# A change to a kernel

A Trainium2 kernel in raw Bass. Each change is traced through the code before it is run; then its result is given, and at the end why.

## The inputs

From the reference program:

~~~python
D_MODEL = 1024
BATCH = 1
SEQ = 128
DEPTH = 1
DEC_BATCH = 1
DEC_SEQ = 1024
PAST_LEN = 128
GRID_W = 64
CHUNK = 128
EPS = 1e-6
SSD_HEADS = 8
SSD_HEADDIM = 64
SSD_WIDTH = SSD_HEADS * SSD_HEADDIM
SSD_GROUPS = 2
SSD_STATE = 128
SSD_CONV = 5
XBC_DIM = SSD_WIDTH + 2 * SSD_GROUPS * SSD_STATE
RET_HEADS = 8
RET_KDIM = 64
RET_VDIM = 64
RET_QK_WIDTH = RET_HEADS * RET_KDIM
RET_V_WIDTH = RET_HEADS * RET_VDIM
ROPE_BASE = 10000.0
MIX_WIDTH = SSD_WIDTH + RET_V_WIDTH
PROJ_WIDTH = SSD_WIDTH + XBC_DIM + 2 * SSD_HEADS + 2 * RET_QK_WIDTH + 2 * RET_V_WIDTH
PEER_HEADS = 8
PEER_NKEYS = 128
PEER_EXPERTS = PEER_NKEYS * PEER_NKEYS
PEER_QDIM = 256
PEER_HALF = PEER_QDIM // 2
PEER_TOPK = 16
PEER_BLOCK = 128
kernel_name = 'hybrid_ssd_retention_peer_diffusion_step'
~~~

The reference program's inputs, by name, type and shape:

~~~text
x_prompt: float32 [1, 128, 1024]
x_sample: float32 [1, 1024, 1024]
state_ssd_fwd: float32 [1, 1, 8, 64, 128]
state_ssd_bwd: float32 [1, 1, 8, 64, 128]
state_ret_fwd: float32 [1, 1, 8, 64, 64]
state_ret_bwd: float32 [1, 1, 8, 64, 64]
c: float32 [1, 1024]
c_ctx: float32 [1024]
w_mod: float32 [1, 1024, 6144]
b_mod: float32 [1, 6144]
ln1_w: float32 [1, 1024]
w_in: float32 [1, 1024, 3600]
conv_w: float32 [1, 5, 1024]
conv_b: float32 [1, 1024]
dt_bias_f: float32 [1, 8]
dt_bias_b: float32 [1, 8]
a_log_f: float32 [1, 8]
a_log_b: float32 [1, 8]
d_skip: float32 [1, 8]
ssm_norm_w: float32 [1, 512]
ret_logit_f: float32 [1, 8]
ret_logit_b: float32 [1, 8]
ret_gn_w: float32 [1, 512]
ret_gn_b: float32 [1, 512]
w_out: float32 [1, 1024, 1024]
ln2_w: float32 [1, 1024]
peer_wq: float32 [1, 1024, 2048]
peer_keys: float32 [1, 8, 2, 128, 128]
peer_u: float32 [1, 16384, 1024]
peer_v: float32 [1, 16384, 1024]
lnf_w: float32 [1024]
~~~

## The kernel

This version passes the check below. Parts that the changes do not touch are left out, as marked.

~~~python
from contextlib import ExitStack
import numpy as np
import concourse.bass as bass
from concourse import mybir
F32 = mybir.dt.float32
F32R = mybir.dt.float32r
U32 = mybir.dt.uint32
BF16 = mybir.dt.bfloat16
ALU = mybir.AluOpType
ACT = mybir.ActivationFunctionType
AXX = mybir.AxisListType.X
UPTO = 99
P = 128
D = 1024
KD = D // P
NT = 9
T = NT * P
GT = 3
DENSE = NT - GT
TE = DENSE * P
# ... lines 21 to 30 left out
NKEY = 128
# ... lines 32 to 35 left out
class Chain:
    def __init__(self, eng, sem):
        self.eng, self.sem, self.base, self.n, self.per = eng, sem, 0, 0, None
    def step(self, n):
# ... lines 40 to 44 left out
        assert self.n == self.per
# ... lines 46 to 55 left out
def clear_sems(nc, sems):
    nums = sorted(s.num for s in sems)
    with nc.Block() as block:
        @block.gpsimd
        def _(pool):
            first = nums[0]
            for a, b in zip(nums, nums[1:] + [None]):
# ... lines 63 to 65 left out
def bcast_rows(row, n=P):
    return bass.AP(tensor=row.tensor, offset=row.offset, ap=[[0, n]] + list(row.ap)[-1:])
# ... lines 68 to 71 left out
        sb = lambda n, s, d=F32: ctx.enter_context(nc.sbuf_tensor(n, s, d))
        sems = []
        sem = lambda n: new_sem(nc, ctx, n, sems)
# ... lines 75 to 135 left out
def norm_transpose(nc, g, v):
    with ExitStack() as ctx:
        sb = lambda n, s, d=F32: ctx.enter_context(nc.sbuf_tensor(n, s, d))
        sems = []
        sem = lambda n: new_sem(nc, ctx, f"nt{v}_{n}", sems)
        xn = [sb(f"xn{v}{i}", [P, D]) for i in range(2)]
        junk = sb(f"ntjunk{v}", [P, D])
        ss = sb(f"ntss{v}", [P, NT])
# ... lines 144 to 163 left out
        def _(act):
            act.sem_inc(banks_free_a, 2)
            if v == 1:
                act.wait_ge(ms_ready, 1)
                act.activation(rs[:], ss[:], ACT.Sqrt).then_inc(root_done, 1)
            def body(t, s, seq):
                act.wait_ge(turned, t + 1)
                for k in range(H):
                    a = act.activation(g.hT[:, k, bass.ds(t * P, P)], g.ps[4 * s + k // 4][:, (k % 4) * P:(k % 4 + 1) * P],
# ... lines 173 to 176 left out
        def _(dve):
            own = Chain(dve, chain_sem)
            dve.sem_inc(banks_free_v, 2)
            if v == 1:
                for t in range(NT):
                    if t % 3 == 0:
                        dve.wait_ge(x_loaded[t // 3], 16)
                    own.link(dve.tensor_tensor_reduce(junk[:], g.X[:, t, :], g.X[:, t, :], 1.0, 0.0, ALU.mult, ALU.add,
                                                      ss[:, t:t + 1]))
                own.link(dve.tensor_scalar(ss[:], ss[:], 1.0 / D, EPS, ALU.mult, ALU.add))
# ... lines 187 to 189 left out
            def scale(t, s):
                dve.wait_ge(xn_free, t + 1)
                dve.tensor_scalar(xn[s][:], g.X[:, t, :], rs[:, bass.ds(t, 1)], None, ALU.mult).then_inc(xn_ready, 1)
            def evac(t, s, seq):
                dve.wait_ge(turned, t + 1)
                for k in range(H, KD):
                    a = dve.tensor_scalar(g.hT[:, k, bass.ds(t * P, P)], g.ps[4 * s + k // 4][:, (k % 4) * P:(k % 4 + 1) * P],
# ... lines 197 to 223 left out
def twin(nc, ctx, name, shape):
    off = nc.sbuf_base
    assert off % 32 == 0
    whole = ctx.enter_context(nc.sbuf_tensor(name, shape, F32))
    return whole, nc.alloc_sbuf_tensor_at(name + "_rest", shape, F32R, offset=off)
def project_in(nc, g):
    PAD = TAPS // 2
    WID = T + 4 * PAD
# ... lines 232 to 236 left out
    with ExitStack() as ctx:
        sb = lambda n, s, d=F32: ctx.enter_context(nc.sbuf_tensor(n, s, d))
        sems = []
        sem = lambda n: new_sem(nc, ctx, f"pi_{n}", sems)
        h_hi = sb("pi_h_hi", [P, KD, T], F32R)
        wx, wx_lo = zip(*(twin(nc, ctx, f"wx{i}", [P, KD, P]) for i in range(2)))
        wx_hi = [sb(f"wx_hi{i}", [P, KD, P], F32R) for i in range(2)]
        pre = [sb(f"pre{i}", [P, WID]) for i in range(2)]
        acc = [sb(f"acc{i}", [P, WID - 2 * PAD]) for i in range(2)]
        cv = [sb(f"cv{i}", [P, T]) for i in range(2)]
        cw, cb = sb("cw", [P, NB, TAPS]), sb("cb", [P, NB])
        wt, wt_lo = zip(*(twin(nc, ctx, f"wt{i}", [P, KD, TW]) for i in range(2)))
# ... lines 249 to 275 left out
        def _(pool):
# ... lines 277 to 285 left out
            with pool.Fori(0, NB // 2 - 1) as i:
                for s in range(2):
                    pool.wait_ge(block_done, i * 2 + s + 1)
                    pool.dma_start(wx[s][:], wv[:, :, bass.ds(i * (2 * P) + (2 + s) * P, P)]).then_inc(wx_loaded[s], 16)
# ... lines 290 to 293 left out
        def _(sp):
# ... lines 295 to 302 left out
            with sp.Fori(0, NB // 2) as i:
                for s in range(2):
                    sp.wait_ge(silu_done, i * 2 + s + 1)
                    sp.dma_start(g.xbc_d[bass.ds(i * (2 * P) + s * P, P), :], cv[s][:]).then_inc(cv_stored[s], 16)
# ... lines 307 to 362 left out
        def _(act):
# ... lines 364 to 387 left out
            def silu(n, s, i):
                act.wait_ge(conv_done, n + 1)
                act.wait_ge(cv_stored[s], i * 16 + 16)
                act.activation(cv[s][:, 0:P], acc[s][:, 0:P], ACT.Silu, bias=cb[:, bass.ds(n, 1)]).then_inc(chain_sem, 1)
                act.activation(cv[s][:, P:T], acc[s][:, LAT:LAT + T - P], ACT.Silu, bias=cb[:, bass.ds(n, 1)]).then_inc(chain_sem, 1)
# ... lines 393 to 419 left out
        def _(dve):
# ... lines 421 to 435 left out
            def conv(n, s):
# ... lines 437 to 439 left out
                for tap in range(TAPS):
                    w = cw[:, bass.ds(n, 1), tap]
                    x = pre[s][:, tap:tap + N]
                    if tap == 0:
                        z = dve.tensor_scalar(acc[s][:], x, w, None, ALU.mult)
                    else:
                        z = dve.scalar_tensor_tensor(acc[s][:], x, w, acc[s][:], ALU.mult, ALU.add)
# ... lines 447 to 481 left out
        sb = lambda n, s, d=F32: ctx.enter_context(nc.sbuf_tensor(n, s, d))
        sems = []
        sem = lambda n: new_sem(nc, ctx, f"dc_{n}", sems)
# ... lines 485 to 590 left out
def heads_bcast(ap):
    return ap.unsqueeze(2).broadcast_to([ap.shape[0], HEADS, HD])
# ... lines 593 to 597 left out
def chunk_terms(nc, g):
    QK, V = slice(0, 2 * W_), 2 * W_
    with ExitStack() as ctx:
        sb = lambda n, s, d=F32: ctx.enter_context(nc.sbuf_tensor(n, s, d))
        sems = []
        sem = lambda n: new_sem(nc, ctx, f"ch_{n}", sems)
# ... lines 604 to 613 left out
        (rot_ready, x_turned, q_turned, k_turned, xB_ready, qT_ready, kT_ready, seg_done, dec_ready, vw_ready, xwf_ready, xwb_ready,
         skip_ready, sr_done, Mr_ready, M_ready, bw_done, fw_done, state_ready, cf_copied, y_done, r_done, y_ready, r_ready, states_out, chain) = (
            sem(n) for n in ("rot", "xT", "qT", "kT", "xB", "qTr", "kTr", "seg", "dec", "vw", "xwf", "xwb", "skip", "sr", "Mr", "M",
# ... lines 617 to 753 left out
        def _(pe):
# ... lines 755 to 778 left out
            for n in range(NT):
# ... lines 780 to 793 left out
                def states(xw, vw, x_bank, r_bank):
# ... lines 795 to 797 left out
                    for h in range(HEADS):
                        cols = slice(h * HD, (h + 1) * HD)
                        mm = pe.matmul(g.ps[r_bank][0:HD, cols], rot[s][:, W_ + h * HD:W_ + (h + 1) * HD], vw[:, cols], start=True, stop=True)
# ... lines 801 to 817 left out
def mix_tokens(nc, g):
    with ExitStack() as ctx:
        sb = lambda n, s, d=F32: ctx.enter_context(nc.sbuf_tensor(n, s, d))
        pair = lambda n, s: [sb(f"{n}{i}", s) for i in range(2)]
        sems = []
        sem = lambda n: new_sem(nc, ctx, f"mx_{n}", sems)
# ... lines 824 to 841 left out
        (sr_copied, inter_done, inter_read, state_ready, gates_ready, scales_ready, ms_ready, root_done, ycat_ready, yT_done, yT_ready,
         out_done, mixed, states_out, chain, zeroed, mixchain) = (
            sem(n) for n in ("srcopied", "inter", "interread", "state", "gates", "scales", "ms", "root", "ycat", "yTd", "yTr",
# ... lines 845 to 902 left out
        def _(act):
            def gates(n):
                s = n % 2
                act.wait_ge(loaded[s], 96 * (n // 2 + 1))
                act.activation(zg[s][:], zg[s][:], ACT.Silu).then_inc(gates_ready, 1)
# ... lines 908 to 922 left out
            gates(0)
            gates(1)
            for n in range(NT):
# ... lines 926 to 937 left out
                if n + 2 < NT:
                    act.wait_ge(ycat_ready, n + 1)
                    gates(n + 2)
# ... lines 941 to 1110 left out
def score_lists(nc, g):
    CH = ((0, GT * P), (GT * P, GT * P + TE // 2), (GT * P + TE // 2, T))
    f = lambda ap: ap.bitcast(F32)
    with ExitStack() as ctx:
        sb = lambda n, s, d=F32: ctx.enter_context(nc.sbuf_tensor(n, s, d))
        sems = []
        sem = lambda n: new_sem(nc, ctx, f"sl_{n}", sems)
        hg_hi = nc.alloc_sbuf_tensor_at("hg_hi", [P, KD, GT * P], F32R, offset=g.big_at + 4 * 10112)
        hg_lo = nc.alloc_sbuf_tensor_at("hg_lo", [P, KD, GT * P], F32R, offset=g.hrow_at)
        w, w_lo = zip(*(twin(nc, ctx, f"wq{i}", [P, KD, P]) for i in range(2)))
        w_hi = [sb(f"wq_hi{i}", [P, KD, P], F32R) for i in range(2)]
        pad = sb("slpad", [P, 1])
        qT = [g.big[:, 4608 + i * T:4608 + (i + 1) * T] for i in range(2)]
        sc = [g.big[:, 4608 + 2 * T:4608 + 3 * T], g.late]
        keys = g.big[:, 8064:8064 + NL * NKEY].rearrange("p (h c) -> p h c", h=NL)
# ... lines 1126 to 1187 left out
            own = Chain(dve, chain)
            for k in range(KD):
                few, many = halves(k)
                dve.wait_ge(h_hi_ready, k + 1)
                dve.tensor_tensor(hg_lo[:, k, :], few, f(hg_hi[:, k, :]), ALU.subtract)
                dve.tensor_tensor(g.h_lo[:, k, :], many, f(g.h_hi[:, k, :]), ALU.subtract).then_inc(h_lo_ready, 1)
            for j in range(NL - 1):
                dve.wait_ge(s_copied, 3 * j + 3)
                top_rounds(dve, own.link, pad, lambda t: sc[j % 2][:, t * P:(t + 1) * P], lambda t: g.best[:, t, j, :],
                           lambda t: g.place[:, t, j * TOPK:(j + 1) * TOPK], NT)
                dve.sem_inc(searched, 1)
        @block.tensor
        def _(pe):
            def query(j):
                pe.wait_ge(w_lo_ready, j + 1)
                for c, (a, b) in enumerate(CH):
                    if j >= 2:
                        pe.wait_ge(q_copied, 3 * (j - 2) + c + 1)
                    for k in range(KD):
                        if j == 0 and c == 0:
                            pe.wait_ge(h_lo_ready, k + 1)
                        hi, lo = ((hg_hi[:, k, :], hg_lo[:, k, :]) if c == 0 else
                                  (g.h_hi[:, k, a - GT * P:b - GT * P], g.h_lo[:, k, a - GT * P:b - GT * P]))
                        for i, (x, h) in enumerate(((w_hi, hi), (w_hi, lo), (w_lo, hi))):
                            mm = pe.matmul(g.ps[3 * (j % 2) + c][:, 0:b - a], x[j % 2][:, k, :], h, start=(k == 0 and i == 0),
                                           stop=(k == KD - 1 and i == 2))
                    mm.then_inc(q_done, 1)
            def score(j):
                pe.wait_ge(q_copied, 3 * j + 3)
                for m in range(3):
                    if 3 * j + m >= 2:
                        pe.wait_ge(s_copied, 3 * j + m - 1)
                    for i in range(3):
                        t = 3 * m + i
                        mm = pe.matmul(g.ps[6 + (3 * j + m) % 2][:, i * P:(i + 1) * P], qT[j % 2][:, t * P:(t + 1) * P], keys[:, j, :],
                                       start=True, stop=True)
                    mm.then_inc(s_done, 1)
            query(0)
            pe.wait_ge(keys_in, 16)
            for j in range(1, NL):
                query(j)
                score(j - 1)
            score(NL - 1)
            pe.wait_ge(q_copied, 3 * NL)
            for q in range(GT):
                for i in range(2):
                    for k in range(4):
                        mm = pe.transpose(g.ps[2 * q + i][:, k * P:(k + 1) * P], g.hT[:, 4 * i + k, q * P:(q + 1) * P], g.ident[:])
                    mm.then_inc(turned, 1)
NE = NKEY
ROWS = tuple(range(0, 64, 16)) + tuple(range(64, 80, 4)) + tuple(range(80, 88))
NCAND = 88
H1 = 60
# ... lines 1241 to 1246 stand in the diff
CT = 32
CHUNKS = TE // CT
HALF = TE // 2
def slots_between(n, a, b, e):
    done = lambda x: n * min(max(x - a, 0), b - a) // (b - a)
    return range(done(e), done(e + 1))
def u_rows_by(e):
    return U1 + (GT * NSEL - U1) * min(max(e + 1 - H1, 0), H2 - H1) // (H2 - H1)
def row_slot(n):
    if n < U1:
        return n % RING1, n // RING1 + 1, n - RING1
    s, c = (n - U1) % RING2, (n - U1) // RING2
    if s < 8:
        return 8 + s, c + 1, n - RING2 if c else U1 - 1
    return s - 4, U1 // RING1 + c + 1, n - RING2 if c else U1 - 1
def hidden_and_gates(nc, g):
    G, R = 8, 2
    PAIRS, THREE = (H2 - H1) // 2, 3
    f = lambda ap: ap.bitcast(F32)
    with ExitStack() as ctx:
        sb = lambda n, s, d=F32: ctx.enter_context(nc.sbuf_tensor(n, s, d))
        sems = []
        sem = lambda n: new_sem(nc, ctx, f"hg_{n}", sems)
        psem = lambda n, k=2: [sem(f"{n}{i}") for i in range(k)]
        pair = lambda n, s, d=F32: [sb(f"{n}{i}", s, d) for i in range(2)]
        uw, u_hi, u_lo = g.uw, g.u_hi, g.u_lo
        so = pair("so", [P, HALF])
        sel3, iota, pad = sb("sel3", [P, 3, TE]), sb("iota", [P, P]), sb("hgpad", [P, 1])
        cand = g.big[:, 4608:4608 + HEADS * NCAND].rearrange("p (h c) -> p h c", h=HEADS)
        wide4, short4, ones = (cand[:, :, 0:64].rearrange("p h (a b) -> p h a b", a=4),
                               cand[:, :, 64:80].rearrange("p h (a b) -> p h a b", a=4), cand[:, :, 80:NCAND])
        half16 = lambda a, n: g.big[:, a:a + n // 2].bitcast(BF16)
        by_akh = lambda ap: ap.rearrange("p (a k h) -> p a k h", k=TOPK, h=HEADS)
        steps, same, hit, part = (by_akh(half16(a, n)) for a, n in ((5376, 2048), (6400, 2048), (7424, 2048), (8448, 1024)))
        placeb = half16(8960, 2 * P).rearrange("p (s a h) -> p s a h", s=2, a=TOPK)
        placed = half16(9088, P).rearrange("p (a h) -> p a h", a=TOPK)
        row_col = g.big[:, 9216:9248]
        top = g.big[:, 9472:9600].rearrange("p (h k) -> p h k", h=HEADS)
        posq = g.big[:, 13696:13696 + 3 * P].bitcast(U32).rearrange("p (c s) -> p c s", c=3)
        pos = posq[:, 0]
        posb = half16(14080, 3 * P).rearrange("p (c k h) -> p c k h", c=3, k=TOPK)
        colb = half16(14272, P).rearrange("p (k h) -> p k h", k=TOPK)
        tmpb = half16(14336, P).rearrange("p (k h) -> p k h", k=TOPK)
        idx = g.big[:, 9728:9728 + 2 * T].rearrange("p (t s k) -> p t s k", s=2, k=NSEL)
        topv = g.big[:, 9728 + 2 * T:9728 + 3 * T].rearrange("p (t k) -> p t k", t=NT)
        den = g.big[:, 9728 + 3 * T:9728 + 3 * T + NT * HEADS]
        first = g.big[:, 13312:13312 + GT * NSEL].rearrange("p (q k) -> p q k", q=GT)
        out = [g.big[:, i * P * CT:(i + 1) * P * CT] for i in range(2)]
        one, two = ([g.hT[:, 2 * i + s, 0:G * P].rearrange("p (g c) -> p g c", c=P) for s in range(R)] for i in range(2))
        rows = [g.hT[:, i, 0:D] for i in range(RING1)] + [g.big[:, 8192 + i * D:8192 + (i + 1) * D] for i in range(8)]
        small, u_loaded, so_stored = sem("small"), g.u_loaded, psem("so")
        u_hi_ready, u_lo_ready, s_done, act_done = g.u_hi_ready, g.u_lo_ready, sem("s"), sem("act")
        u_lo_mid = sem("ulomid")
        top_ready, exp_done, sel_ready, turned, sel_copied = sem("top"), sem("exp"), sem("sel"), sem("turned"), sem("selc")
        hot_ready, pair_ready, prod, copied, g_stored = sem("hot"), sem("pair"), sem("prod"), sem("copied"), psem("gst")
        picked, row_loaded, dots_done, gelu_done, added = sem("picked"), g.hg_rows, sem("dots"), sem("gelu"), sem("added")
        chain = sem("chain")
        over_a = lambda ap: ap.unsqueeze(1).broadcast_to([P, TOPK, TOPK, HEADS])
        over_k = lambda ap: ap.unsqueeze(2).broadcast_to([P, TOPK, TOPK, HEADS])
        ctx.callback(clear_sems, nc, sems)
        block = ctx.enter_context(nc.Block())
        @block.sync
        def _(sp):
            sp.dma_start(iota[:], g.iota_d).then_inc(small, 16)
            sp.dma_start(row_col, g.row_col_d).then_inc(small, 16)
            sp.sem_inc(so_stored[0], 16)
            sp.sem_inc(so_stored[1], 16)
            def store(e, b):
                sp.wait_ge(act_done, e * 2 + b + 1)
                sp.dma_start(g.s_d[bass.ds(e, 1), :, b * HALF:(b + 1) * HALF].rearrange("o p t -> p (o t)"), so[b][:]).then_inc(so_stored[b], 16)
# ... lines 1317 to 1322 stand in the diff
                                        (H2 // 2 - 1, NE // 2 - 2, u_lo_ready, 3 + H1 - H2)):
                with sp.Fori(j0, j1) as j:
                    for s in range(2):
                        for b in range(2):
                            store(j * 2 + s, b)
                        load(j * 2 + (s + 4), s, freed, j * 2 + (s + base))
# ... lines 1329 to 1334 stand in the diff
        def _(act):
            def split_u(e, s, j):
                act.wait_ge(u_loaded[s], j * 16 + 16)
                act.activation(u_hi[s][:], uw[s][:], ACT.Copy).then_inc(u_hi_ready, 1)
            def gelu_half(e, s, b):
                act.wait_ge(s_done, e * 2 + b + 1)
                act.wait_ge(so_stored[b], e * 16 + 16)
                act.activation(so[b][:], g.ps[4 + 2 * s + b][:, 0:HALF], ACT.Gelu_apprx_tanh).then_inc(act_done, 1)
            def gelu(e, s):
                gelu_half(e, s, 0)
                gelu_half(e, s, 1)
            def plain(e, s, j):
                gelu(e, s)
                split_u(e + 2, s, j + 1)
            act.sem_inc(copied, 2 * R)
            act.sem_inc(g_stored[0], 16)
            act.sem_inc(g_stored[1], 16)
            plain(0, 0, 0)
            plain(1, 1, 0)
            with act.Fori(1, H1 // 2 - 1) as j:
                plain(j * 2, 0, j)
                plain(j * 2 + 1, 1, j)
            act.wait_ge(top_ready, 1)
            act.activation(topv, topv, ACT.Exp).then_inc(exp_done, 1)
            plain(H1 - 2, 0, H1 // 2 - 1)
            plain(H1 - 1, 1, H1 // 2 - 1)
            for d in range(DENSE):
                act.wait_ge(turned, d + 1)
                act.activation(sel3[:, :, d * P:(d + 1) * P], g.ps[d % 4][:, 0:3 * P].rearrange("p (c t) -> p c t", c=3),
                               ACT.Copy).then_inc(sel_copied, 1)
            def evacuate(r):
                s, t = r // 4 % 2, r % 4 * G
                if r % 4 == 0:
                    act.wait_ge(g_stored[s], r // 8 * 16 + 16)
                for b in range(2):
                    act.wait_ge(prod, r * 2 + b + 1)
                    act.activation(out[s].rearrange("p (c t) -> p t c", t=CT)[:, t + b * (G // 2):t + (b + 1) * (G // 2), :],
                                   g.ps[2 * (r % 2) + b][:].rearrange("p (t c) -> p t c", c=P), ACT.Copy).then_inc(copied, 1)
                if r + R < TE // G:
                    put_gates(r + R, r % R)
            def store_gates(c):
                act.wait_ge(copied, 8 * (c + 1) + 2 * R)
                act.dma_start(g.gates_d[c].rearrange("p b t -> p (b t)"), out[c % 2]).then_inc(g_stored[c % 2], 16)
            def put_gates(r, s):
                act.wait_ge(hot_ready, r * 2 + 1)
                for q in range(G):
                    z = act.activation(one[s][:, q], one[s][:, q], ACT.Identity, scale=sel3[:, 2, r * G + q:r * G + q + 1])
                z.then_inc(pair_ready, 1)
            put_gates(0, 0)
            put_gates(1, 1)
            for e in range(H1, NE):
                for b in range(2):
                    i = (e - H1) % 2 * 2 + b
                    if e < H2 and i < THREE:
# ... lines 1389 to 1393 left out
                if e + 2 < NE:
# ... lines 1395 to 1398 left out
            for s in range(2):
                act.wait_ge(g_stored[s], 16 * (CHUNKS // 2 + 1))
        @block.gpsimd
        def _(pool):
            def gather(n):
# ... lines 1404 to 1414 left out
                pool.indirect_dma_start(rows[slot], None, table, bass.IndirectOffsetOnAxis(ap=g.pick[q][:, i:i + 1], axis=0)).then_inc(row_loaded[slot], 16)
# ... lines 1416 to 1418 left out
            for e in range(NE):
# ... lines 1420 to 1425 left out
                for n in slots_between(V1, H2 - 1, NE - 2, e):
                    gather(GT * NSEL + n)
                if e + 2 < H1 or H2 <= e + 2 < NE:
                    low(e + 2)
        @block.vector
        def _(dve):
            own = Chain(dve, chain)
            link = own.link
            def dot(n):
                slot, many, _ = row_slot(n)
                dve.wait_ge(row_loaded[slot], 16 * many)
# ... lines 1437 to 1491 left out
            assert n == U1
# ... lines 1493 to 1508 left out
            def group(r):
# ... lines 1510 to 1512 left out
                for i, hot in enumerate((one[s], two[s])):
# ... lines 1514 to 1523 left out
            assert n == GT * NSEL
# ... lines 1525 to 1527 left out
            for n in range(V1):
                q, i = n % GT, n // GT
                slot, many, _ = row_slot(GT * NSEL + n)
                dve.wait_ge(row_loaded[slot], 16 * many)
                if n < GT:
                    z = dve.tensor_scalar(g.hrow[:, q], rows[slot], g.dots[:, q, i:i + 1], None, ALU.mult)
                else:
                    dve.wait_ge(added, n - GT + 1)
                    z = dve.scalar_tensor_tensor(g.hrow[:, q], rows[slot], g.dots[:, q, i:i + 1], g.hrow[:, q], ALU.mult, ALU.add)
                z.then_inc(added, 1)
        @block.tensor
        def _(pe):
            def half(e, s, b, first=False, split=u_lo_ready, base=0):
                if b == 0:
                    pe.wait_ge(split, e + (base + 1))
                if not first:
                    pe.wait_ge(act_done, e * 2 + (b - 3))
                for k in range(KD):
                    for i, (u, h) in enumerate(((u_hi, g.h_hi), (u_hi, g.h_lo), (u_lo, g.h_hi))):
                        mm = pe.matmul(g.ps[4 + 2 * s + b][:, 0:HALF], u[s][:, k, :], h[:, k, b * HALF:(b + 1) * HALF],
                                       start=(k == 0 and i == 0), stop=(k == KD - 1 and i == 2))
                mm.then_inc(s_done, 1)
            def hidden(e, s, first=False, base=0):
                half(e, s, 0, first, u_lo_ready, base)
                half(e, s, 1, first)
            def product(r, q):
                pe.wait_ge(hot_ready, r * 2 + 2)
                pe.wait_ge(pair_ready, r + 1)
                for b in range(2):
                    pe.wait_ge(copied, r * 2 + b + 1)
                    for c in range(G // 2):
                        mm = pe.matmul(g.ps[2 * (q % 2) + b][:, c * P:(c + 1) * P], one[q % R][:, b * (G // 2) + c], two[q % R][:, b * (G // 2) + c],
                                       start=True, stop=True)
                    mm.then_inc(prod, 1)
            hidden(0, 0, True)
            hidden(1, 1, True)
            with pe.Fori(1, H1 // 2) as j:
                hidden(j * 2, 0)
                hidden(j * 2 + 1, 1)
            pe.wait_ge(sel_ready, 1)
            for d in range(DENSE):
                if d >= 4:
                    pe.wait_ge(sel_copied, d - 3)
                for c, x in enumerate((idx[:, GT + d, 0], idx[:, GT + d, 1], topv[:, GT + d])):
                    mm = pe.transpose(g.ps[d % 4][:, c * P:(c + 1) * P], x, g.ident[:])
                mm.then_inc(turned, 1)
            pe.wait_ge(sel_copied, DENSE)
            with pe.Fori(0, PAIRS // 2) as m:
                for k in range(4):
                    for b in range(2):
                        i = k % 2 * 2 + b
                        if i < THREE:
                            product(m * (2 * THREE) + (k // 2 * THREE + i), k // 2 * THREE + i)
                        half(m * 4 + (H1 + k), k % 2, b, False, u_lo_mid, -H1)
            with pe.Fori(H2 // 2, NE // 2) as j:
                hidden(j * 2, 0, False, H1 - H2)
                hidden(j * 2 + 1, 1, False, H1 - H2)
VO = GT * NSEL - V1
SHARE = (2, 3, 5, 2)
# ... lines 1587 to 1593 stand in the diff
        sb = lambda n, s, d=F32: ctx.enter_context(nc.sbuf_tensor(n, s, d))
# ... lines 1595 to 1610 stand in the diff
        ms_ready, root_done, chain, fin, stored = (sem(n) for n in ("ms", "root", "chain", "fin", "st"))
        ctx.callback(clear_sems, nc, sems)
        block = ctx.enter_context(nc.Block())
        tile_rows = lambda t: g.x1_d[t * P:(t + 1) * P, :]
        @block.sync
# ... lines 1616 to 1629 stand in the diff
                for i in range(2):
                    sp.wait_ge(a_ready, m * (2 * BL) + BL * (i - 1))
                    gates(m * 2 + i, i)
                    sp.wait_ge(bank_done, m * (4 * TR) + 2 * TR * (i - 1))
                    loads(m * 2 + i, i)
            for n in range(NT):
                sp.wait_ge(fin, n + 1)
                t = FINISH[n]
                sp.dma_start(g.y_all[t * P:(t + 1) * P, :], x[t]).then_inc(stored, 16)
            sp.wait_ge(stored, 16 * NT)
        @block.scalar
        def _(act):
            act.dma_start(g2[:], bcast_rows(g.mod_d[1, 5 * D:6 * D])).then_inc(g2_in, 16)
            def ready(e, s, m):
                act.wait_ge(v_loaded[s], m * 16 + 16)
                act.activation(v_hi[s][:], vw[s][:], ACT.Copy).then_inc(v_hi_ready, 1)
                act.wait_ge(a_ready, e + 1)
                act.activation(a_hi[s][:], a[s][:], ACT.Copy).then_inc(a_hi_ready, 1)
            def root(i):
                act.wait_ge(ms_ready, i + 1)
                act.activation(ss[:, 3 * i:3 * i + 3], ss[:, 3 * i:3 * i + 3], ACT.Sqrt).then_inc(root_done, 1)
            with act.Fori(0, NE // RING - 1) as m:
                for s in range(RING):
                    ready(m * RING + s, s, m)
            for s in range(RING - 3):
                ready(NE - RING + s, s, NE // RING - 1)
            root(0)
            for s in range(RING - 3, RING):
                ready(NE - RING + s, s, NE // RING - 1)
            root(1)
            root(2)
        @block.gpsimd
        def _(pool):
            pool.wait_ge(a_ready, BL + 1)
            for n in range(VO):
                m = V1 + n
                if n >= NU:
                    pool.wait_ge(added, n - NU + 1)
                pool.indirect_dma_start(rows[n % NU], None, g.v_rows, bass.IndirectOffsetOnAxis(ap=g.pick[m % GT][:, m // GT:m // GT + 1], axis=0)).then_inc(row_loaded[n % NU], 16)
            pool.wait_ge(added, VO)
            pool.dma_start(g2_first, bcast_rows(g.mod_d[0, 5 * D:6 * D])).then_inc(first_in, 16)
            for t in range(NT - 2):
                pool.dma_start(x[t], tile_rows(t)).then_inc(first_in if t < GT else dense_in, 16)
            pool.wait_ge(first_done, 1)
            pool.dma_start(x[NT - 2], tile_rows(NT - 2)).then_inc(late_in, 16)
            pool.dma_start(lnf, bcast_rows(g.lnf)).then_inc(late_in, 16)
            pool.wait_ge(first_done, 2)
            pool.dma_start(x[NT - 1], tile_rows(NT - 1)).then_inc(late_in, 16)
        @block.vector
        def _(dve):
            own = Chain(dve, chain)
            def add_row(n):
                m = V1 + n
                q, i = m % GT, m // GT
                dve.wait_ge(row_loaded[n % NU], 16 * (n // NU + 1))
# ... lines 1685 to 1691 left out
            def gated(e):
                s, i = e % RING, e // BL
                dve.wait_ge(a_loaded[s], 16 * (e // RING + 1))
                dve.wait_ge(g_loaded[i % 2], 16 * (i // 2 + 1))
                by = a[s][:].rearrange("p (j t) -> p j t", t=CT)
                dve.tensor_tensor(by, by, gt[i % 2][:, :, (e % BL) * CT:(e % BL + 1) * CT], ALU.mult).then_inc(a_ready, 1)
                dve.wait_ge(v_hi_ready, e + 1)
                dve.tensor_tensor(v_lo[s][:], vw[s][:], f(v_hi[s][:]), ALU.subtract).then_inc(v_lo_ready, 1)
                dve.wait_ge(a_hi_ready, e + 1)
                dve.tensor_tensor(a_lo[s][:], a[s][:], f(a_hi[s][:]), ALU.subtract).then_inc(a_lo_ready, 1)
            def take(j, t):
                for q in range(2):
                    dve.wait_ge(bank_done, 2 * (TR * j + t) + q + 1)
                    part = acc[:, t, q * 512:(q + 1) * 512]
                    if j == 0:
                        z = dve.tensor_copy(part, g.ps[6 + q][:])
                    else:
                        dve.wait_ge(bank_read, 2 * (TR * (j - 1) + t) + q + 3)
                        z = dve.tensor_tensor(part, part, g.ps[6 + q][:], ALU.add)
                    z.then_inc(bank_read, 1)
            def finish(c, t, y):
                own.link(dve.tensor_tensor(x[t], x[t], y, ALU.add))
                own.link(dve.tensor_tensor_reduce(y, x[t], x[t], 1.0 / D, EPS, ALU.mult, ALU.add, ss[:, c:c + 1]))
            def finish_first(q):
# ... lines 1716 to 1719 left out
                own.link(dve.tensor_tensor(y, y, g2_first if q == 0 else g2[:], ALU.mult))
                finish(q, q, y)
                dve.sem_inc(first_done, 1)
            def finish_kept(t):
                dve.wait_ge(tile_done, t + 1)
                for q in range(2):
                    z = dve.tensor_tensor(yp[t][:, q * 512:(q + 1) * 512], g.ps[2 * t + q][:], g2[:, q * 512:(q + 1) * 512], ALU.mult)
                own.link(z)
                finish(FINISH.index(GT + t), GT + t, yp[t])
            def finish_taken(t):
                take(NB - 1, t)
                dve.wait_ge(bank_read, 2 * (TR * (NB - 1) + t) + 4)
                y = acc[:, t]
                own.link(dve.tensor_tensor(y, y, g2[:], ALU.mult))
                finish(FINISH.index(GT + TP + t), GT + TP + t, y)
            def scale(i):
                dve.wait_ge(root_done, i + 1)
                own.link(dve.reciprocal(ss[:, 3 * i:3 * i + 3], ss[:, 3 * i:3 * i + 3]))
                for c in range(3 * i, 3 * i + 3):
                    t = FINISH[c]
                    dve.scalar_tensor_tensor(x[t], x[t], ss[:, c:c + 1], lnf, ALU.mult, ALU.mult).then_inc(fin, 1)
            step = 0
            for e in range(BL + 1):
                gated(e)
            for j in range(NB - 1):
                for t in range(TR):
                    take(j, t)
                    if j == NB - 3 and t == TR - 1:
                        for q in range(GT):
                            finish_first(q)
                    for e in ((1,), (2, 3), ())[t]:
                        gated(BL * (j + 1) + e)
                    step = rows_between(step, SHARE[t])
                if j < NB - 2:
                    gated(BL * (j + 2))
# ... lines 1755 to 1764 left out
            finish_taken(1)
            scale(1)
            finish_kept(2)
            finish_taken(2)
            dve.sem_inc(ms_ready, 1)
            scale(2)
        @block.tensor
        def _(pe):
            pe.sem_inc(bank_read, 2)
            def three(bank, s, t, q, start, stop):
                for i, (aa, v) in enumerate(((a_hi, v_hi), (a_hi, v_lo), (a_lo, v_hi))):
                    mm = pe.matmul(bank[:], aa[s][:, t * P:(t + 1) * P], v[s][:, q * 512:(q + 1) * 512],
                                   start=(start and i == 0), stop=(stop and i == 2), skip_group_check=True)
                return mm
            def kept(j, i, k, first=False):
                pe.wait_ge(v_lo_ready, j * BL + (k + 1))
                pe.wait_ge(a_lo_ready, j * BL + (k + 1))
                for t in range(TP):
                    for q in range(2):
                        three(g.ps[2 * t + q], i * BL + k, t, q, first, False)
            def taken(j, i, t):
                for q in range(2):
                    pe.wait_ge(bank_read, j * (2 * TR) + (2 * t + q + 1))
                    for k in range(BL):
                        mm = three(g.ps[6 + q], i * BL + k, TP + t, q, k == 0, k == BL - 1)
                    mm.then_inc(bank_done, 1)
            def period(j, i):
                taken(j, i, 0)
                kept(j + 1, 1 - i, 0)
                taken(j, i, 1)
                kept(j + 1, 1 - i, 1)
                taken(j, i, 2)
                kept(j + 1, 1 - i, 2)
                kept(j + 1, 1 - i, 3)
            def last_kept(t):
                pe.wait_ge(v_lo_ready, NE)
                pe.wait_ge(a_lo_ready, NE)
                for q in range(2):
                    for k in range(BL):
                        mm = three(g.ps[2 * t + q], BL + k, t, q, False, k == BL - 1)
                mm.then_inc(tile_done, 1)
            for k in range(BL):
                kept(0, 0, k, k == 0)
            with pe.Fori(0, NB // 2 - 1) as m:
                for i in range(2):
                    period(m * 2 + i, i)
            for t in range(TR):
                taken(NB - 2, 0, t)
            for t in range(TP):
                last_kept(t)
                taken(NB - 1, 1, t)
def program(nc, g, ctx):
    sb = lambda n, s, d=F32: ctx.enter_context(nc.sbuf_tensor(n, s, d))
    lasting = []
# ... lines 1819 to 1824 stand in the diff
    g.ps = [ctx.enter_context(nc.psum_tensor(f"ps{i}", [P, 512], F32)) for i in range(8)]
    g.ident = sb("ident", [P, P])
    g.gain, g.shift = sb("gain", [P, 2, KD, 2]), sb("shift", [P, 2, KD, 2])
    g.rs0 = sb("rs0", [P, 16])[:, 0:NT]
    g.hT, g.hT_lo = twin(nc, ctx, "hT", [P, KD, T])
    with nc.sbuf_tensor("X0", [P, NT, D], F32) as g.X:
        modulation(nc, g)
        norm_transpose(nc, g, 0)
    project_in(nc, g)
    with ExitStack() as mixer:
        sb = lambda n, s, d=F32: mixer.enter_context(nc.sbuf_tensor(n, s, d))
        g.DT, g.EC, g.WD, g.CD, g.NC = (sb(n, [P, NR, 16]) for n in ("DT", "EC", "WD", "CD", "NC"))
        g.SB, g.SBr = sb("SB", [P, NT + 1, W_]), sb("SBr", [HD, NT + 1, W_])
        with ExitStack() as masks:
            sb = lambda n, s, d=F32: masks.enter_context(nc.sbuf_tensor(n, s, d))
            g.cum, g.mask, g.eye = sb("cum", [P, NR, 16]), sb("mask", [P, 2, 4 * P], F32R), sb("eye", [P, P], F32R)
            g.Dret = sb("Dret", [P, HEADS, P])
            flat = g.hT[:].rearrange("p k t -> p (k t)")
            g.ch_tk = [flat[:, i * 3 * W_:(i + 1) * 3 * W_] for i in range(3)]
            g.ch_xb = [flat[:, 9 * W_ + i * D:9 * W_ + (i + 1) * D].rearrange("p (c t) -> p c t", c=KD) for i in range(3)]
            g.ch_rope, g.ch_skip = sb("rope", [P, NT, 96]), sb("skip", [P, W_])
            decay_terms(nc, g)
            chunk_terms(nc, g)
        mix_tokens(nc, g)
    with ExitStack() as peer:
        g.hrow_at = nc.sbuf_base
        g.hrow = peer.enter_context(nc.sbuf_tensor("hrow", [P, GT, D], F32))
        g.dots = peer.enter_context(nc.sbuf_tensor("dots", [P, GT, NSEL], F32))[:]
        g.pick = [g.hT[:, q, D:T].bitcast(U32) for q in range(GT)]
        g.gate01 = [g.hT[:, GT + q, D:T] for q in range(GT)]
        with ExitStack() as wide:
            sb = lambda n, s, d=F32: wide.enter_context(nc.sbuf_tensor(n, s, d))
            g.h_hi, g.h_lo = sb("h_hi", [P, KD, TE], F32R), sb("h_lo", [P, KD, TE], F32R)
            g.big_at = nc.sbuf_base
            g.big = sb("big", [P, NKEY * P])
            g.uw, g.u_hi, g.u_lo = ([sb(f"{n}{i}", [P, KD, P], d) for i in range(2)] for n, d in (("uw", F32), ("u_hi", F32R), ("u_lo", F32R)))
            g.best = g.big[:, 0:2304].rearrange("p (t h k) -> p t h k", t=NT, h=NL)
            g.place = g.big[:, 2304:4608].bitcast(U32).rearrange("p (t h k) -> p t (h k)", t=NT, h=NL)
            g.late = g.big[:, 15232:15232 + T]
            score_lists(nc, g)
            hidden_and_gates(nc, g)
        outputs(nc, g)
def rope_tables():
    nf = HD // 4
    inv = np.float32(10000.0) ** (-np.arange(nf, dtype=np.float32) / np.float32(nf))
    t = np.arange(T - P)
    out = np.zeros((T, 2, 48), np.float32)
    out[:, :, 0:32] = 1.0
    for half, pos in enumerate((t // 64, t % 64)):
        ang = (pos.astype(np.float32)[:, None] * inv[None, :]).astype(np.float32)
        out[P:, half, 0:16] = out[P:, half, 16:32] = np.cos(ang.astype(np.float64))
        out[P:, half, 32:48] = np.sin(ang.astype(np.float64))
    return np.concatenate([out[:, :, 0:32].reshape(T, 64), out[:, :, 32:].reshape(T, 32)], 1)
def kernel(**inputs):
    import concourse.bacc as bacc
    from concourse.bass_utils import run_bass_kernel_spmd
    A = {k: np.asarray(v) for k, v in inputs.items()}
    f = np.ascontiguousarray
    rows = lambda a: f(np.broadcast_to(a, (P,) + a.shape))
    tok = np.arange(P)
    arrays = {
        "x_all": f(np.concatenate([A["x_prompt"][0], A["x_sample"][0]], 0)),
        "c_cols": f(np.stack([A["c_ctx"], A["c"][0]], 1).reshape(KD, P, 2).transpose(1, 0, 2)),
        "w_mod": f(A["w_mod"][0][:, 0:2 * D]),
        "w_modT": f(np.stack([A["w_mod"][0][:, i * D:(i + 1) * D].T for i in (2, 3, 4, 5)]).reshape(4 * KD, P, D)),
        "b_mod_cols": f(np.broadcast_to(A["b_mod"][0][2 * D:].reshape(4, KD, P).transpose(2, 0, 1)[..., None], (P, 4, KD, 2))),
        "c_rows": f(np.stack([A["c_ctx"], A["c"][0]])),
        "b_mod2": f(np.broadcast_to(A["b_mod"][0], (2, 6 * D))),
        "ln_cols": f(np.broadcast_to(np.stack([A["ln1_w"][0], A["ln2_w"][0]]).reshape(2, KD, P).transpose(2, 0, 1)[..., None],
                                     (P, 2, KD, 2))),
        "ident_d": np.eye(P, dtype=np.float32),
        "w_xbc": f(A["w_in"][0][:, 512:512 + XBC]),
        "w_tok": f(np.concatenate([A["w_in"][0][:, 0:512], A["w_in"][0][:, REST0:], A["w_in"][0][:, 512 + XBC:REST0],
                                   np.zeros((D, TC - (PROJ - XBC)), np.float32)], 1)),
        "conv_w_cols": f(A["conv_w"][0].reshape(TAPS, XBC // P, P).transpose(2, 1, 0)),
        "conv_b_cols": f(A["conv_b"][0].reshape(XBC // P, P).T),
        "dt_biases": rows(np.concatenate([A["dt_bias_f"][0], A["dt_bias_b"][0]])),
        "a_logs": rows(np.concatenate([A["a_log_f"][0], A["a_log_b"][0]])),
        "ret_logits": rows(np.concatenate([A["ret_logit_f"][0], A["ret_logit_b"][0]])),
        "tri_d": f(np.stack([tok[:, None] <= tok[None], tok[:, None] >= tok[None], tok[:, None] >= 0 * tok[None]], 1).astype(np.float32)),
        "mneg_d": f(np.tile(np.stack([np.where(tok[None] < tok[:, None], NEG, 0), np.where(tok[None] >= tok[:, None], NEG, 0)], 1)
                            .astype(np.float32), (1, 1, 4))),
        "rope_d": rope_tables(),
        "ssd_fwd_T": f(A["state_ssd_fwd"][0, 0].transpose(2, 0, 1).reshape(P, W_)),
        "ssd_bwd_T": f(A["state_ssd_bwd"][0, 0].transpose(2, 0, 1).reshape(P, W_)),
        "ret_fwd_T": f(A["state_ret_fwd"][0, 0].transpose(2, 0, 1).reshape(HD, W_)),
        "ret_bwd_T": f(A["state_ret_bwd"][0, 0].transpose(2, 0, 1).reshape(HD, W_)),
        "skip_row": f(np.repeat(A["d_skip"][0], HD)),
        "ssm_w": A["ssm_norm_w"][0],
        "gn_w": A["ret_gn_w"][0],
        "gn_b": A["ret_gn_b"][0],
        "w_out": A["w_out"][0],
        "peer_wq": A["peer_wq"][0],
        "keys_T": f(A["peer_keys"][0].reshape(2 * HEADS, NKEY, P).transpose(2, 0, 1)),
        "row_col_d": rows(np.concatenate([np.asarray(ROWS), np.arange(TOPK)]).astype(np.float32)),
        "iota_d": f(np.broadcast_to(np.arange(P, dtype=np.float32), (P, P))),
        "u_T": f(A["peer_u"][0].reshape(NKEY, NKEY, KD, P).transpose(1, 3, 2, 0)),
        "peer_v": A["peer_v"][0].reshape(NKEY, NKEY, D),
# ... lines 1923 to 1927 left out
    for name, a in arrays.items():
        g.__dict__[name] = nc.dram_tensor(name, a.shape, mybir.dt.from_np(a.dtype), kind="ExternalInput").ap()
    scratch = {"mod_d": (2, 6 * D), "xbc_d": (XBC, T), "tok_d": (T, TC), "rec_d": (T, 3 * W_), "cfr_d": (NT, HD, W_), "q_d": (NT, HD, HEADS, P), "x1_d": (T, D),
               "gates_d": (CHUNKS, P, NKEY, CT), "s_d": (NKEY, P, TE)}
    for name, shape in scratch.items():
        g.__dict__[name] = nc.dram_tensor(name, shape, F32, kind="Internal").ap()
    g.v_rows = g.peer_v.rearrange("a b d -> (a b) d")
    g.wq_blocks = g.peer_wq.rearrange("(k p) (j c) -> j p k c", p=P, c=P)
    outs = {"y_all": (T, D), "ssd_f_out": (P, W_), "ssd_b_out": (P, W_), "ret_f_out": (HD, W_), "ret_b_out": (HD, W_)}
    for name, shape in outs.items():
        g.__dict__[name] = nc.dram_tensor(name, shape, F32, kind="ExternalOutput").ap()
# ... lines 1939 to 1944 left out
~~~

## The check

Each version is built for the chip and then run in the instruction-level simulator with its race detector on. The run must end, and the outputs must be finite and agree with the reference within bounds. A version can fail by a data race, a semaphore race, a deadlock, NaN or inf, wrong values, a read of memory that it has not written, or a refusal by the build. The simulator fills memory that was never written with NaN and refuses most reads of bytes that still belong to an earlier tile.

## Change 1, to the kernel above

~~~diff
--- before.py
+++ after.py
@@ -1241,6 +1241,7 @@
 H2 = H1 + 64
 NU = 8
 RING1, RING2 = 8, 12
+BL = 4
 U1 = 128
 LEAD = 8
 V1 = 12
@@ -1317,6 +1318,14 @@
             def load(e, s, freed, many):
                 sp.wait_ge(freed, many)
                 sp.dma_start(uw[s][:], g.u_T[bass.ds(e, 1)].rearrange("o p k c -> p (o k) c")).then_inc(u_loaded[s], 16)
+            def first_v():
+                for b in range(2):
+                    sp.wait_ge(g_stored[b], 16 * (CHUNKS // 2 + 1))
+                gt0, v0, a0 = g.big[:, 0:BL * TE], g.big[:, BL * TE:BL * (TE + D)], g.big[:, BL * (TE + D):BL * (TE + D) + TE]
+                sp.dma_start(gt0.rearrange("p (j t) -> p j t", t=BL * CT), g.gates_d[:, :, 0:BL, :].rearrange("j p b t -> p j (b t)")).then_inc(g.ou_gates[0], 16)
+                sp.dma_start(a0, g.s_d[0]).then_inc(g.ou_a[0], 16)
+                for k in range(BL):
+                    sp.dma_start(v0[:, k * D:(k + 1) * D], g.peer_v[:, k, :]).then_inc(g.ou_v[k], 16)
             load(2, 0, u_lo_ready, 1)
             load(3, 1, u_lo_ready, 2)
             for j0, j1, freed, base in ((0, H1 // 2 - 1, u_lo_ready, 3), (H1 // 2 - 1, H2 // 2 - 1, u_lo_mid, 3 - H1),
@@ -1329,6 +1338,8 @@
             for e in range(NE - 4, NE):
                 for b in range(2):
                     store(e, b)
+                if e == NE - 3:
+                    first_v()
             for b in range(2):
                 sp.wait_ge(so_stored[b], 16 * (NE + 1))
         @block.scalar
@@ -1587,7 +1598,7 @@
 STEPS = sum(SHARE) * 29
 FINISH = (0, 1, 2, 3, 6, 4, 7, 5, 8)
 def outputs(nc, g):
-    RING, BL, TP = 8, 4, 3
+    RING, TP = 8, 3
     NB, TR = NE // BL, DENSE - TP
     f = lambda ap: ap.bitcast(F32)
     with ExitStack() as ctx:
@@ -1595,16 +1606,21 @@
         sems = []
         sem = lambda n: new_sem(nc, ctx, f"ou_{n}", sems)
         psem = lambda n, k=RING: [sem(f"{n}{i}") for i in range(k)]
-        vw, v_lo = zip(*(twin(nc, ctx, f"vw{i}", [P, D]) for i in range(RING)))
+        v_hi = [sb(f"v_hi{i}", [P, D], F32R) for i in range(RING)]
+        gt1, g2 = sb("gt1", [P, TE // CT, BL * CT]), sb("g2", [P, D])
+        assert nc.sbuf_base == g.big_at
+        gt = [sb("gt0", [P, TE // CT, BL * CT]), gt1]
+        vw, v_lo = zip(*(twin(nc, ctx, f"vw{i}", [P, D]) for i in range(BL)))
         a, a_lo = zip(*(twin(nc, ctx, f"ga{i}", [P, TE]) for i in range(RING)))
-        v_hi, a_hi = ([sb(f"{n}{i}", [P, w], F32R) for i in range(RING)] for n, w in (("v_hi", D), ("a_hi", TE)))
-        gt = [sb(f"gt{i}", [P, TE // CT, BL * CT]) for i in range(2)]
-        acc, g2, ss = sb("acc", [P, TR, D]), sb("g2", [P, D]), sb("fnss", [P, NT])
+        more, more_lo = zip(*(twin(nc, ctx, f"vw{i}", [P, D]) for i in range(BL, RING)))
+        vw, v_lo = vw + more, v_lo + more_lo
+        a_hi = [sb(f"a_hi{i}", [P, TE], F32R) for i in range(RING)]
+        acc, ss = sb("acc", [P, TR, D]), sb("fnss", [P, NT])
         rows = [g.hT[:, i, 0:D] for i in range(NU)]
         x = [g.hT[:, i, 0:D] for i in range(NT - 1)] + [g.hrow[:, 1]]
         g2_first, lnf = x[NT - 2], g.hrow[:, 0]
         yp = [gt[0][:].rearrange("p j t -> p (j t)")[:, i * D:(i + 1) * D] for i in range(TP)]
-        v_loaded, a_loaded, row_loaded, g_loaded = psem("vl"), psem("al"), g.ou_rows, psem("gl", 2)
+        v_loaded, a_loaded, row_loaded, g_loaded = g.ou_v, g.ou_a, g.ou_rows, g.ou_gates
         v_hi_ready, v_lo_ready, a_ready, a_hi_ready, a_lo_ready = (sem(n) for n in ("vhi", "vlo", "a", "ahi", "alo"))
         bank_done, bank_read, tile_done = sem("bank"), sem("read"), sem("tile")
         added, g2_in, first_in, dense_in, late_in, first_done = (sem(n) for n in ("added", "g2", "xq", "xd", "late", "qdone"))
@@ -1616,14 +1632,15 @@
         def _(sp):
             def gates(j, i):
                 sp.dma_start(gt[i][:], g.gates_d[:, :, bass.ds(j * BL, BL), :].rearrange("j p b t -> p j (b t)")).then_inc(g_loaded[i], 16)
+            def load_a(e, s):
+                sp.dma_start(a[s][:], g.s_d[bass.ds(e, 1), :, :].rearrange("o p t -> p (o t)")).then_inc(a_loaded[s], 16)
             def loads(j, i):
                 for k in range(BL):
                     s, one = i * BL + k, bass.ds(j * BL + k, 1)
                     sp.dma_start(vw[s][:], g.peer_v[:, one, :].rearrange("p o d -> p (o d)")).then_inc(v_loaded[s], 16)
-                    sp.dma_start(a[s][:], g.s_d[one, :, :].rearrange("o p t -> p (o t)")).then_inc(a_loaded[s], 16)
-            gates(0, 0)
-            loads(0, 0)
-            sp.wait_ge(v_loaded[1], 16)
+                    load_a(j * BL + k, s)
+            for k in range(1, BL):
+                load_a(k, k)
             gates(1, 1)
             loads(1, 1)
             with sp.Fori(1, NB // 2) as m:
@@ -1819,6 +1836,7 @@
     sem = lambda n: new_sem(nc, ctx, n, lasting)
     g.pi_small, g.pi_wx, g.pi_wt = sem("pi_small"), [sem(f"pi_wx{i}") for i in range(2)], [sem(f"pi_wt{i}") for i in range(2)]
     g.hg_rows, g.ou_rows = [sem(f"hg_row{i}") for i in range(16)], [sem(f"ou_row{i}") for i in range(NU)]
+    g.ou_v, g.ou_a, g.ou_gates = [sem(f"ou_vl{i}") for i in range(8)], [sem(f"ou_al{i}") for i in range(8)], [sem(f"ou_gl{i}") for i in range(2)]
     g.ch_small, g.ch_loaded = sem("ch_small"), [sem(f"ch_ld{i}") for i in range(3)]
     g.u_loaded, g.u_hi_ready, g.u_lo_ready = [sem(f"hg_ul{i}") for i in range(2)], sem("hg_uhi"), sem("hg_ulo")
     ctx.callback(clear_sems, nc, lasting)
~~~

### Trace

1. The diff, hunk by hunk.
 - `BL = 4` becomes a module name.
 - `first_v()` is new on the sync engine in `hidden_and_gates`. It waits on `g_stored[0..1]`, then starts six DMAs into `g.big[:, 0:7936]`, raising `g.ou_gates[0]`, `g.ou_a[0]`, `g.ou_v[0..3]`.
 - It is called at `e == NE - 3`, after both stores of e = 125.
 - `outputs` loses its local `BL`.
 - The SBUF order in `outputs` becomes `v_hi` x8, `gt1`, `g2`, an assert, `gt0`, `vw0..3`, `ga0..7`, `vw4..7`, `a_hi`, `acc`, `fnss`. Its load semaphores come from `g`.
 - The sync prologue drops `gates(0, 0)`, `loads(0, 0)` and one wait, and gains `load_a(k, k)` for k = 1..3.
 - Eighteen lasting semaphores are added in `program`.

2. Does the assert hold? `g.big_at` is the base after `hrow`, `dots`, `h_hi`, `h_lo`. Each of the last two is 8*768*4 = 24576 B, so the gap is 49152 B. When `outputs` runs, `wide` has closed, so the base is just after `dots`. The new prefix is `v_hi` 8*4096 = 32768, `gt1` 24*128*4 = 12288 and `g2` 4096: 49152 B. The bases are equal. The set of tensors is the old one reordered, so the total does not grow.

3. Do the early bytes land under the later names? `gt0` takes 3072 floats from `big_at`, and `BL * TE` = 3072. `vw0..3` take 3072..7168, and `BL * (TE + D)` = 7168. `ga0` takes 7168..7936. The slices `v0[:, k*D:(k+1)*D]` are `vw[k]`. The `twin` calls add an alias at the same offset and no bytes, and every size is a multiple of 32. The match is exact.

4. Shapes. `gt0.rearrange("p (j t) -> p j t", t=BL * CT)` is [128, 24, 128]. The source `g.gates_d[:, :, 0:BL, :]` is (24, 128, 4, 32), turned into [128, 24, 128]. The last pair merges, since b steps by 32 and t has 32. `g.s_d[0]` is [128, 768], and `g.peer_v[:, k, :]` is [128, 1024]. On the SBUF side only dim 0 walks partitions. All are F32 with no cast, legal from the sync queue. `gates(0, 0)` took the same slice, and `vw[k]` took the same expert k.

5. Is `big[:, 0:7936]` free at that moment? `out[i]` covers 0..4096 and 4096..8192. ACT writes it, and `store_gates` reads it after waiting on `copied`. `g_stored[b]` starts at 16 and gets 12 stores of 16 from 24 chunks: 208. The new wait is 16*(12+1) = 208, so every store has landed. The Trainium skill's page on DMA says that the full increment means the data has landed. This covers both the reuse of `out` and the read of `gates_d`.
 Older users of that range include `cand`, `steps`, `same`, `hit` and the lists. They lie under `out`, which ACT has since overwritten whole, so they are ordered before the stores.

6. Can anything still running touch the range after e = 125? Gathered rows in `big` start at 8192, above 7936; the other row slots are in `hT`. The late vector loop reads `rows[slot]`, `g.dots` and `g.hrow`. The PE reads `h_hi`, `h_lo`, `u_hi`, `u_lo`, all outside `big`. The scratch output of `dot` is in lines left out; the printed lines place nothing in the range.

7. Is `s_d[0]` on HBM by then? Sync has not itself waited on `so_stored` for e = 0. Before `store(125, 1)` it waits for `act_done` >= 252. ACT's `gelu_half(125, s, b)` waited for `so_stored[b]` >= 125*16+16 = 2016, that is, the initial 16 plus stores 0..124. Both halves of expert 0 therefore landed before `act_done` reached 252, and the chain is transitive.

8. Could the sync engine deadlock there? While it waits on `g_stored`, the stores of e = 126 and 127 are held. `gelu(126)` needs stores through 125, already issued, so ACT can get through e = 126. `gelu(127)` needs store 126. The last chunk must therefore be issued before `gelu(127)` blocks. There are 96 evacuations, three per pair over 32 pairs, confined to `e < H2`. r = 95 is at e = 123, b = 0. The exact `store_gates` call is in lines left out. After the ACT loop only the final waits on `g_stored` are printed, and a store lagging up to e = 126 would still be safe.
 Do the weight loads still arrive? The last sync loop ends at j = 61, loading experts 126 and 127 before e = 124. No load stands behind `first_v`. PE's products for the last rounds need `hot_ready`, `pair_ready` and `copied`, none from sync. No cycle follows.

9. Semaphores across the phase change. `ctx.callback(clear_sems, nc, sems)` in `hidden_and_gates` clears only the list `sems`; the new ones are in `lasting`. A DMA of `first_v` still in flight at the end of the block raises a semaphore nobody clears until the end of the program. `g_stored` is cleared after the block, past the sync engine's wait. That wait is on the final total of each semaphore, so no subset of increments can meet it. The old names `ou_vl*`, `ou_al*`, `ou_gl*` are no longer made in `outputs`, so there is no duplicate. The visible lists, with eighteen more, stay under the 256 on the core, of which some are reserved.

10. Counts in `outputs`. Slots 0..3 of `v_loaded` get 16 from `first_v`. `a_loaded[0]` gets 16 there, and `a_loaded[1..3]` get 16 from `load_a`. `g_loaded[0]` gets 16 there. `gates(1, 1)` and `loads(1, 1)` feed slots 4..7. First trip: ACT waits `v_loaded[0]` >= 16 and the vector engine `a_loaded[0]` >= 16 and `g_loaded[0]` >= 16; all are met. At m = 1, i = 0, sync waits `a_ready` >= 8-4 = 4 before `gates(2, 0)`, and `bank_done` >= 12-6 = 6 before `loads(2, 0)`, raising slots 0..3 to 32. At m = 15, i = 1 it issues j = 31 and the totals reach 16*16 = 256. `gated(127)` waits for 16*(15+1) = 256. Agreed.

11. Was the removed `sp.wait_ge(v_loaded[1], 16)` guarding anything? The transfers after it go to `gt1`, `vw4..7` and `ga4..7`, disjoint from the first group and read by nobody yet. It only spaced issue, so nothing is lost.

12. New overlays. `ga1..3` lie at 7936..10240 of the old `big`, where vector rows were being read. `gt1`, `v_hi` and `g2` lie over `h_hi`/`h_lo`, read by the PE to the end. All these are written only inside the `outputs` block, after the former block has ended on every engine. `s_d[1..3]` are complete, because sync waits `so_stored` >= 16*(NE+1) first. The vector engine multiplies `a[0]` in place only after `a_loaded[0]`, and `yp` reuses `gt[0]` only in the finishing steps, after its last gates were used. These close.

13. Weighing. The riskiest access is the DMA into `g.big[:, 0:7936]` while the hidden phase still runs. It is closed by `sp.wait_ge(g_stored[b], 16 * (CHUNKS // 2 + 1))` together with rows starting at 8192. The address match closes by 49152 = 49152. What remains are the unseen place of the last `store_gates` and the unseen scratch of `dot`. The forecast is that the version runs to the end and agrees.

Verdict before the run: it passes the check (chance of passing: 88 in 100).

### Result

The version read memory that it had not written, or went out of bounds.

~~~text
RuntimeError: Attempt to read data for sbuf tensor ga0 (id: 185) accessed memory that's potentially conflicting with
  - big (line 1874, 
~~~

## Trying a fix

The message, cut after "line 1874,", refuses a read of `ga0` (id 185) over bytes still belonging to `big`; 1874 belongs to the latter. `first_v`, added by the change, writes floats 7168..7936 through `g.big`; `gated(0)` then reads them through `a[0]`. The dropped `loads(0, 0)` used to rewrite them as `ga0`. Address and semaphore agree, but the read comes under a name that never wrote. `gt0` and `vw0..3` have the same slip at floats 0..3072 and 3072..7168. One handle must make both the early write and the later reads. Handles placed in `program` while `big` is open serve both blocks and keep the early loads; the tensors in `outputs` keep reserving space and placing the `twin` aliases.

~~~diff
--- before.py
+++ after.py
@@ -1322,9 +1322,8 @@
                 for b in range(2):
                     sp.wait_ge(g_stored[b], 16 * (CHUNKS // 2 + 1))
-                gt0, v0, a0 = g.big[:, 0:BL * TE], g.big[:, BL * TE:BL * (TE + D)], g.big[:, BL * (TE + D):BL * (TE + D) + TE]
-                sp.dma_start(gt0.rearrange("p (j t) -> p j t", t=BL * CT), g.gates_d[:, :, 0:BL, :].rearrange("j p b t -> p j (b t)")).then_inc(g.ou_gates[0], 16)
-                sp.dma_start(a0, g.s_d[0]).then_inc(g.ou_a[0], 16)
+                sp.dma_start(g.early_g[:], g.gates_d[:, :, 0:BL, :].rearrange("j p b t -> p j (b t)")).then_inc(g.ou_gates[0], 16)
+                sp.dma_start(g.early_a[:], g.s_d[0]).then_inc(g.ou_a[0], 16)
                 for k in range(BL):
-                    sp.dma_start(v0[:, k * D:(k + 1) * D], g.peer_v[:, k, :]).then_inc(g.ou_v[k], 16)
+                    sp.dma_start(g.early_v[k][:], g.peer_v[:, k, :]).then_inc(g.ou_v[k], 16)
             load(2, 0, u_lo_ready, 1)
             load(3, 1, u_lo_ready, 2)
@@ -1610,9 +1609,10 @@
         gt1, g2 = sb("gt1", [P, TE // CT, BL * CT]), sb("g2", [P, D])
         assert nc.sbuf_base == g.big_at
-        gt = [sb("gt0", [P, TE // CT, BL * CT]), gt1]
+        sb("gt0", [P, TE // CT, BL * CT])
+        gt = [g.early_g, gt1]
         vw, v_lo = zip(*(twin(nc, ctx, f"vw{i}", [P, D]) for i in range(BL)))
         a, a_lo = zip(*(twin(nc, ctx, f"ga{i}", [P, TE]) for i in range(RING)))
         more, more_lo = zip(*(twin(nc, ctx, f"vw{i}", [P, D]) for i in range(BL, RING)))
-        vw, v_lo = vw + more, v_lo + more_lo
+        vw, v_lo, a = g.early_v + more, v_lo + more_lo, (g.early_a,) + a[1:]
         a_hi = [sb(f"a_hi{i}", [P, TE], F32R) for i in range(RING)]
         acc, ss = sb("acc", [P, TR, D]), sb("fnss", [P, NT])
@@ -1876,4 +1876,8 @@
             g.big_at = nc.sbuf_base
             g.big = sb("big", [P, NKEY * P])
+            early = lambda n, s, o: nc.alloc_sbuf_tensor_at(n, s, F32, offset=g.big_at + 4 * o)
+            g.early_g = early("early_g", [P, TE // CT, BL * CT], 0)
+            g.early_v = tuple(early(f"early_v{k}", [P, D], BL * TE + k * D) for k in range(BL))
+            g.early_a = early("early_a", [P, TE], BL * (TE + D))
             g.uw, g.u_hi, g.u_lo = ([sb(f"{n}{i}", [P, KD, P], d) for i in range(2)] for n, d in (("uw", F32), ("u_hi", F32R), ("u_lo", F32R)))
             g.best = g.big[:, 0:2304].rearrange("p (t h k) -> p t h k", t=NT, h=NL)
~~~

Each of the six early regions is now written and read through one handle, as `hg_hi` already is inside `big`; offsets 0, 3072 and 7168 floats match the reserved tensors, and no space or count changes. New risks are a handle that outlives the closing of `big`, and a hidden write into 0..7936 by the left-out part of `dot`. `twin` shows that later writes under an overlapping alias are accepted, so a pass is likely. Chance of passing: 86 in 100.

The patched version passed the check.

The run confirms that the early writes and later reads pass the check once they share `early_g`, `early_v` and `early_a`; the patched version was not run on a chip. Bytes, DMAs and waits stay as they were, so the patch only quiets the check and gives up no overlap. The cause's "used to rewrite them as `ga0`" is false: before the change `ga0` began 16384 bytes below `g.big_at`. The hunks were not tested singly.

## Why change 1 failed

The rule comes from the check: most reads of bytes that still belong to an earlier tile are refused. Before the change, `gates(0, 0)` and `loads(0, 0)` filled these buffers inside `outputs`, through the tensors that were read. On a chip the same bytes would be read, each after the full 16 of its DMA semaphore, which the Trainium skill's DMA page says means that all data has landed. Only the checker appears to object (not run).

The trace in hindsight. Step 3 went wrong. It asked whether the early bytes land "under the later names" and closed on "The match is exact", an equality of addresses, which does not settle ownership for the check. The printed code showed the gap: `sb` and `twin` create `gt0`, `vw0` to `vw3` and `ga0` inside `outputs`, after the writes through `g.big`, and the prologue no longer loads them. Step 10 counted the semaphore increments for these slots, correctly, without asking which tensor name each DMA wrote. Step 12 closed the vector engine's access to `a[0]`, the read that was refused, on `a_loaded[0]` alone. Step 13 then counted the address match as closed and left ownership out of what remains. Step 9 concerns semaphores, not ownership of the bytes. The sums 49152, 208, 2016 and 256 stand, and step 13's named risk, the reuse of `big` during the hidden phase, is not what failed; the patched version passed with that reuse in place.

To carry over. When a prefetch is moved ahead of the allocation of its destination, check that it writes through the same tensor that the consumer reads; equal offsets and complete semaphore counts do not satisfy a check on which tensor owns the bytes.
